# Rebalancing the depthwise-convolution taps between TensorE and VectorE, moving the recurrent branch's low-part split to GpSimd, and shifting the second layer-norm statistic on TensorE

A Trainium2 kernel in raw Bass, reviewed for correctness before it was run.

## The reference

~~~python
import math
import jax, jax.numpy as jnp
from jax import lax
import numpy as np
D_MODEL = 2048
BATCH = 1
SEQ = 256
DEPTH = 2
PLE_DIM = 256
D_A = D_MODEL // 2
A_GROUPS = 8
CONV_A_WIDTH = 31
D_B = D_MODEL // 2
RG_HEADS = 8
RG_HEAD_DIM = D_B // RG_HEADS
CONV_B_WIDTH = 4
RG_C = 8.0
SB_HEADS = 16
SB_HEAD_DIM = D_MODEL // SB_HEADS
BLOCK_Q = 128
D_FF = 4 * D_MODEL
N_EVEN = (DEPTH + 1) // 2
N_ODD = DEPTH // 2
EPS = 1e-6
D_IN_REC = 2 * D_A + 2 * D_B
kernel_name = "hybrid_conformer_rglru_stickbreaking_trunk"
def rms_norm(x, g):
    xf = x.astype(jnp.float32)
    y = xf * lax.rsqrt(jnp.mean(xf * xf, axis=-1, keepdims=True) + EPS)
    return (y * g.astype(jnp.float32)).astype(x.dtype)
def layer_norm(x, g, b):
    xf = x.astype(jnp.float32)
    mu = jnp.mean(xf, axis=-1, keepdims=True)
    var = jnp.mean(jnp.square(xf - mu), axis=-1, keepdims=True)
    y = (xf - mu) * lax.rsqrt(var + EPS)
    return (y * g.astype(jnp.float32) + b.astype(jnp.float32)).astype(x.dtype)
def causal_depthwise_conv(x, w, b):
    k_width = w.shape[0]
    out = lax.conv_general_dilated(
        x, w[:, None, :].astype(x.dtype), window_strides=(1,), padding=[(k_width - 1, 0)],
        dimension_numbers=("NWC", "WIO", "NWC"), feature_group_count=x.shape[-1])
    return out + b
def rg_lru(x, w_a, b_a, w_x, b_x, lam):
    bsz, seq, ch = x.shape
    xh = x.reshape(bsz, seq, RG_HEADS, RG_HEAD_DIM)
    r = jax.nn.sigmoid(jnp.einsum("bshi,hij->bshj", xh, w_a).reshape(bsz, seq, ch) + b_a)
    i = jax.nn.sigmoid(jnp.einsum("bshi,hij->bshj", xh, w_x).reshape(bsz, seq, ch) + b_x)
    log_a = -RG_C * r.astype(jnp.float32) * jax.nn.softplus(-lam.astype(jnp.float32))
    a = jnp.exp(log_a)
    mult = jnp.sqrt(-jnp.expm1(2.0 * log_a))
    u = mult * (i * x).astype(jnp.float32)
    def combine(c1, c2):
        a1, u1 = c1
        a2, u2 = c2
        return a1 * a2, a2 * u1 + u2
    _, h = lax.associative_scan(combine, (a, u), axis=1)
    return h.astype(x.dtype)
def conv_recurrent_mixer(hn, w_in, conv_a_w, conv_a_b, ln_a_g, ln_a_b,
                         conv_b_w, conv_b_b, w_rg_a, b_rg_a, w_rg_x, b_rg_x, rg_lambda, w_out):
    u = hn @ w_in
    a_val, a_gate, xr, gr = jnp.split(u, [D_A, 2 * D_A, 2 * D_A + D_B], axis=-1)
    ya = a_val * jax.nn.sigmoid(a_gate)
    ya = causal_depthwise_conv(ya, conv_a_w, conv_a_b)
    ya = jax.nn.silu(layer_norm(ya, ln_a_g, ln_a_b))
    xr = causal_depthwise_conv(xr, conv_b_w, conv_b_b)
    yb = rg_lru(xr, w_rg_a, b_rg_a, w_rg_x, b_rg_x, rg_lambda) * jax.nn.gelu(gr)
    return jnp.concatenate([ya, yb], axis=-1) @ w_out
def stick_breaking_attention(q, k, v):
    bsz, nh, seq, dh = q.shape
    n_blocks = seq // BLOCK_Q
    scale = 1.0 / math.sqrt(dh)
    q_blocks = q.reshape(bsz, nh, n_blocks, BLOCK_Q, dh).transpose(2, 0, 1, 3, 4)
    key_pos = jnp.arange(seq)
    def one_block(args):
        q_blk, blk_idx = args
        z = jnp.einsum("bhqd,bhkd->bhqk", q_blk, k,
                       preferred_element_type=jnp.float32) * scale
        q_pos = blk_idx * BLOCK_Q + jnp.arange(BLOCK_Q)
        mask = key_pos[None, :] < q_pos[:, None]
        log_one_minus = jnp.where(mask, -jax.nn.softplus(z), 0.0)
        key_axis = log_one_minus.ndim - 1
        tail = lax.cumsum(log_one_minus, axis=key_axis, reverse=True) - log_one_minus
        log_w = jax.nn.log_sigmoid(z) + tail
        w = jnp.where(mask, jnp.exp(log_w), 0.0)
        return jnp.einsum("bhqk,bhkd->bhqd", w.astype(v.dtype), v)
    out = lax.map(one_block, (q_blocks, jnp.arange(n_blocks)))
    return out.transpose(1, 2, 0, 3, 4).reshape(bsz, nh, seq, dh)
def stick_breaking_mixer(hn, w_qkv, w_o):
    bsz, seq, _ = hn.shape
    qkv = hn @ w_qkv
    q, k, v = jnp.split(qkv, 3, axis=-1)
    to_heads = lambda t: t.reshape(bsz, seq, SB_HEADS, SB_HEAD_DIM).transpose(0, 2, 1, 3)
    o = stick_breaking_attention(to_heads(q), to_heads(k), to_heads(v))
    o = o.transpose(0, 2, 1, 3).reshape(bsz, seq, D_MODEL)
    return o @ w_o
def squared_relu_mlp(hn, w_up, w_down):
    return jnp.square(jax.nn.relu(hn @ w_up)) @ w_down
def setup_inputs(seed: int = 0) -> dict:
    key = jax.random.key(seed)
    ks = jax.random.split(key, 32)
    f32 = jnp.float32
    nrm = lambda k, shape, fan_in: jax.random.normal(k, shape, f32) * (fan_in ** -0.5)
    gain = lambda k, shape: 1.0 + 0.05 * jax.random.normal(k, shape, f32)
    small = lambda k, shape: 0.02 * jax.random.normal(k, shape, f32)
    a_c = jax.random.uniform(ks[16], (N_EVEN, D_B), f32, 0.9, 0.999)
    a0 = a_c ** (1.0 / RG_C)
    rg_lambda = jnp.log(a0) - jnp.log1p(-a0)
    return {
        "x": jax.random.normal(ks[0], (BATCH, SEQ, D_MODEL), f32),
        "p": jax.random.normal(ks[1], (DEPTH, BATCH, SEQ, PLE_DIM), f32),
        "norm_mix_g": gain(ks[2], (DEPTH, D_MODEL)),
        "norm_mlp_g": gain(ks[3], (DEPTH, D_MODEL)),
        "norm_ple_g": gain(ks[4], (DEPTH, D_MODEL)),
        "norm_f_g": gain(ks[5], (D_MODEL,)),
        "w_in_rec": nrm(ks[6], (N_EVEN, D_MODEL, D_IN_REC), D_MODEL),
        "conv_a_w": nrm(ks[7], (N_EVEN, CONV_A_WIDTH, D_A), CONV_A_WIDTH),
        "conv_a_b": small(ks[8], (N_EVEN, D_A)),
        "ln_a_g": gain(ks[9], (N_EVEN, D_A)),
        "ln_a_b": small(ks[10], (N_EVEN, D_A)),
        "conv_b_w": nrm(ks[11], (N_EVEN, CONV_B_WIDTH, D_B), CONV_B_WIDTH),
        "conv_b_b": small(ks[12], (N_EVEN, D_B)),
        "w_rg_a": nrm(ks[13], (N_EVEN, RG_HEADS, RG_HEAD_DIM, RG_HEAD_DIM), RG_HEAD_DIM),
        "b_rg_a": small(ks[14], (N_EVEN, D_B)),
        "w_rg_x": nrm(ks[15], (N_EVEN, RG_HEADS, RG_HEAD_DIM, RG_HEAD_DIM), RG_HEAD_DIM),
        "b_rg_x": small(ks[17], (N_EVEN, D_B)),
        "rg_lambda": rg_lambda,
        "w_out_rec": nrm(ks[18], (N_EVEN, D_A + D_B, D_MODEL), D_A + D_B),
        "w_qkv": nrm(ks[19], (N_ODD, D_MODEL, 3 * D_MODEL), D_MODEL),
        "w_o_attn": nrm(ks[20], (N_ODD, D_MODEL, D_MODEL), D_MODEL),
        "w_mlp_up": nrm(ks[21], (DEPTH, D_MODEL, D_FF), D_MODEL),
        "w_mlp_down": nrm(ks[22], (DEPTH, D_FF, D_MODEL), D_FF),
        "w_ple_proj": nrm(ks[23], (DEPTH, PLE_DIM, D_MODEL), PLE_DIM),
        "w_ple_gate": nrm(ks[24], (DEPTH, D_MODEL, D_MODEL), D_MODEL),
    }
def reference(x, p, norm_mix_g, norm_mlp_g, norm_ple_g, norm_f_g, w_in_rec, conv_a_w, conv_a_b,
              ln_a_g, ln_a_b, conv_b_w, conv_b_b, w_rg_a, b_rg_a, w_rg_x, b_rg_x, rg_lambda,
              w_out_rec, w_qkv, w_o_attn, w_mlp_up, w_mlp_down, w_ple_proj, w_ple_gate):
    h = x
    for i in range(DEPTH):
        j = i // 2
        hn = rms_norm(h, norm_mix_g[i])
        if i % 2 == 0:
            mix = conv_recurrent_mixer(hn, w_in_rec[j], conv_a_w[j], conv_a_b[j], ln_a_g[j], ln_a_b[j],
                                       conv_b_w[j], conv_b_b[j], w_rg_a[j], b_rg_a[j], w_rg_x[j],
                                       b_rg_x[j], rg_lambda[j], w_out_rec[j])
        else:
            mix = stick_breaking_mixer(hn, w_qkv[j], w_o_attn[j])
        h = h + mix
        h = h + squared_relu_mlp(rms_norm(h, norm_mlp_g[i]), w_mlp_up[i], w_mlp_down[i])
        gate = jax.nn.sigmoid(rms_norm(h, norm_ple_g[i]) @ w_ple_gate[i])
        h = h + (p[i] @ w_ple_proj[i]) * gate
    return rms_norm(h, norm_f_g)
_drawn_inputs = setup_inputs
def setup_inputs(seed=0):
    import zlib
    import numpy as np
    out = dict(_drawn_inputs(seed))
    spreads = {}
    factors = {'norm_ple_g': 7.326, 'conv_a_b': 3.157, 'ln_a_b': 6.832, 'b_rg_a': 52.824, 'b_rg_x': 29.04}
    for name, (base, spread) in spreads.items():
        noise = np.random.default_rng([zlib.crc32(name.encode()), seed]).standard_normal(out[name].shape)
        drawn = base * np.exp(spread * noise) if base else spread * noise
        out[name] = __import__('jax').numpy.asarray(drawn.astype(out[name].dtype))
    for name, factor in factors.items():
        out[name] = (out[name] * factor).astype(out[name].dtype)
    return out
~~~

## The kernel before

This version passed the check below.

Parts that the change does not touch are left out, as marked.

~~~python
from contextlib import ExitStack
import concourse.bass as bass
from concourse import mybir
P = 128
D = 2048
T = 256
DA = D // 2
DB = D // 2
CA = 31
CB = 4
DH = 128
NT = D // P
NG = D // T
NRAW = 4
NSPL = 8
EPS = 1e-6
PAD_A = CA - 1
PAD_B = CB - 1
XRP = PAD_B + T + 1
ALU = mybir.AluOpType
ACT = mybir.ActivationFunctionType
F32 = mybir.dt.float32
F32R = mybir.dt.float32r
AX_X = mybir.AxisListType.X
G_REC, C_REC = 0, 2
C_RG = 16
G_GLU, C_GLU = 8, 34
G_OUTB, C_OUTB = 16, 66
G_PLE0, C_PLE0 = 24, 82
G_OUTA, C_OUTA = 32, 87
G_MLP0, C_MLP0 = 40, 103
G_GATE0, C_GATE0 = 104, 359
G_QKV, C_QKV = 112, 391
G_PLE1, C_PLE1 = 136, 487
G_OUT1, C_OUT1 = 144, 492
G_MLP1, C_MLP1 = 152, 524
G_GATE1, C_GATE1 = 216, 780
CHUNKS = 812
H_MLP0, H_GATE0, H_OUT1, H_MLP1, H_GATE1 = 0, 32, 40, 48, 80
NDG = 22
TAPS_PE = (14, 14, 14, 12)
TAPS_POOL = 12
FIRSTS = CA - TAPS_POOL
def taps_upto(pair):
    return sum(TAPS_PE[:pair])
def steps_upto(pair):
    return sum(FIRSTS + CA - n for n in TAPS_PE[:pair])
NPROD = 5
def prod_slot(pair, k):
    return (pair * TAPS_POOL + k) % NPROD
def pool_adds(pair, k):
    return pair * (TAPS_POOL - 1) + max(k, 1)
LAM_STEPS = 17
OUT_PIECES = ((0, 2), (2, 6), (6, 11), (11, 16))
SUMMED = tuple(k for k in range(C_GLU + 17, C_PLE0, 2) if (k - C_GLU - 17) % 8 < 6)
def cuts(m):
    return m - sum(1 for k in SUMMED if k < m)
def sums(m):
    return sum(1 for k in SUMMED if k < m and k % NSPL == m % NSPL)
GAIN = 0
CONV_A_W = GAIN + 7 * NT
CONV_A_B = CONV_A_W + 8 * CA
LN_G = CONV_A_B + 8
LN_B = LN_G + 8
CONV_B_W = LN_B + 8
CONV_B_B = CONV_B_W + 8 * CB
RG_BA = CONV_B_B + 8
RG_BX = RG_BA + 8
LAMBDA = RG_BX + 8
NPAR = LAMBDA + 8
def trunk(nc, xT, pT, par, w_in, w_rg_a, w_rg_x, w_out, w_qkv, w_o, w_up, w_down, w_proj, w_gate, outT):
    with ExitStack() as ctx:
        def sb(name, shape, dt=F32):
            return ctx.enter_context(nc.sbuf_tensor(name, shape, dt))
        def sem(name):
            return ctx.enter_context(nc.semaphore(name))
        raw = sb("raw", [P, NRAW, 4, 256])
        spl = sb("spl", [P, NSPL, 4, 2, 256], F32R)
        h = sb("h", [P, NT, T])
        cross = sb("cross", [P, 2, T])
        tv = sb("tv", [P, 2, T])
        nacc = sb("nacc", [P, T])
# ... lines 83 to 94 left out
        XA = sb("XA", [P, NT, 2, T], F32R)
        with nc.sbuf_tensor("glu", [P, 8, PAD_A + T], F32) as glu, \
                nc.sbuf_tensor("xrp", [P, 2, XRP], F32) as xrp, \
                nc.sbuf_tensor("rest", [P, 8 * 2 * T - 8 * (PAD_A + T) - 2 * XRP], F32) as rest, \
                nc.sbuf_tensor("rg", [P, 8, 2, T], F32) as rg:
            prod = rest[:, 0:NPROD * T].rearrange("p (k n) -> p k n", k=NPROD)
        XB = sb("XB", [P, NT, 2, T], F32R)
        with nc.sbuf_tensor("qk0", [P, 2, 2, 2, T], F32R) as qk0, nc.sbuf_tensor("v0", [P, 2, 2, T], F32R) as v0, \
                nc.sbuf_tensor("te", [P, 2, 384], F32) as te:
            pass
        pp = sb("pp", [P, NT, T])
        with nc.sbuf_tensor("wrg", [P, 2, 4, 2, 256], F32R) as wrg:
            pass
        with nc.sbuf_tensor("mlt", [P, 8, T], F32) as mlt, nc.sbuf_tensor("dec", [P, 8, T], F32) as dec:
            pass
        with nc.sbuf_tensor("y", [P, 8, T], F32) as y, nc.sbuf_tensor("y2", [P, T], F32) as y2, \
                nc.sbuf_tensor("dg", [P, NDG, P], F32) as dg, nc.sbuf_tensor("ident", [P, P], F32) as ident:
# ... lines 112 to 117 left out
        ps = ctx.enter_context(nc.psum_tensor("ps", [P, 4, 512], F32))
        Z = ctx.enter_context(nc.psum_tensor("Z", [P, 2, 512], F32))
        O = ctx.enter_context(nc.psum_tensor("O", [P, 2, 512], F32))
# ... lines 121 to 174 left out
        rg_done = sem("rg_done")
        rg_act = sem("rg_act")
        rg_vec = sem("rg_vec")
        ln_part = sem("ln_part")
# ... lines 179 to 204 left out
        ple_done = sem("ple_done")
        yb_tiles = sem("yb_tiles")
        ya_tiles = sem("ya_tiles")
        lam_abs = sem("lam_abs")
# ... lines 209 to 227 left out
        def _(sp):
# ... lines 229 to 303 left out
            for i in range(4):
                load_group(C_GLU + 8 * i, 0, w_in[0], i * 256)
                load_group(C_GLU + 8 * i + 4, 0, w_in[0], i * 256 + DA)
            half_square(C_OUTB, w_out[0], DA)
            load_ple(C_PLE0, 0)
            half_square(C_OUTA, w_out[0], 0)
# ... lines 310 to 321 left out
            load_ple(C_PLE1, 1)
            square(C_OUT1, w_o[0])
            mlp(1, C_MLP1)
            square(C_GATE1, w_gate[1])
            for q, (t0, t1) in enumerate(OUT_PIECES):
                sp.wait_ge(out_ready, q + 1)
                sp.dma_start(outT[t0 * P:t1 * P, :].rearrange("(t p) n -> p t n", p=P),
                             h[:, t0:t1, :]).then_inc(stored, 16)
            sp.wait_ge(stored, 64)
        @block.gpsimd
        def _(pool):
            pool.memset(onesD[:, :], 1.0 / D)
            pool.memset(onesA[:, :], 1.0 / DA)
            pool.memset(epsb[:, :], EPS)
            pool.memset(y2[:, 0:P], 1.0)
            pool.memset(glu[:, :, 0:PAD_A], 0.0)
            pool.memset(xrp[:, :, 0:PAD_B], 0.0)
            pool.memset(tl[:, 0, 0:P], -1.0)
            pool.memset(tl[:, 1, 0:P], 1.0).then_inc(consts_ready, 1)
            pool.wait_ge(consts_ready, 1)
            pool.affine_select(out=tl[:, 0, P:2 * P], in_=tl[:, 0, 0:P], compare_op=ALU.is_ge, fill=0.0, base=0,
                               pattern=[[-1, P]], channel_multiplier=1)
            pool.affine_select(out=ident[:, :], in_=y2[:, 0:P], compare_op=ALU.is_equal, fill=0.0, base=0,
                               pattern=[[-1, P]], channel_multiplier=1)
            pool.affine_select(out=mask[:, :], in_=tl[:, 1, 0:P], compare_op=ALU.is_gt, fill=0.0, base=0,
                               pattern=[[1, P]], channel_multiplier=-1).then_inc(consts_ready, 1)
            for n, m in enumerate(SUMMED):
                pool.wait_ge(hi_ready, m + 1)
                w = spl[:, m % NSPL, :, :, :]
                pool.tensor_tensor(w[:, :, 1, :], raw[:, m % NRAW, :, :], w[:, :, 0, :].bitcast(F32),
                                   ALU.subtract).then_inc(lo_summed[m % NSPL], 16)
                pair, turn = n // 3, n % 3
                for k in range(max(1, turn * TAPS_POOL // 3), (turn + 1) * TAPS_POOL // 3):
                    pool.wait_ge(prod_ready, pair * TAPS_POOL + k + 1)
                    o = y[:, 2 * pair, :]
                    if k == 1:
                        pool.tensor_tensor(o, prod[:, prod_slot(pair, 0), :], prod[:, prod_slot(pair, 1), :],
                                           ALU.add).then_inc(pool_step, 1)
                    else:
                        pool.wait_ge(pool_step, pool_adds(pair, k - 1))
                        pool.tensor_tensor(o, o, prod[:, prod_slot(pair, k), :], ALU.add).then_inc(pool_step, 1)
            pool.wait_ge(att_tiles, 8)
            pool.memset(tl[:, 0, 0:P], 1.0).then_inc(ident_ready, 1)
            pool.wait_ge(ident_ready, 1)
            pool.affine_select(out=tl[:, 1, 0:P], in_=tl[:, 0, 0:P], compare_op=ALU.is_equal, fill=0.0, base=0,
                               pattern=[[-1, P]], channel_multiplier=1).then_inc(ident_ready, 1)
        @block.tensor
        def _(pe):
            def hi_product(b, m, q, o, x, kt, start, tokens_out):
                c, w = slice(o * P, (o + 1) * P), spl[:, m % NSPL, :, :, :]
                if tokens_out:
                    pe.matmul(ps[:, b + o, :], x[:, kt, 0, c], w[:, q, :, :], start=start, stop=False)
                else:
                    pe.matmul(ps[:, b + o, :], w[:, q, 0, c], x[:, kt, :, :], start=start, stop=False)
            def lo_product(b, m, q, o, x, kt, stop, tokens_out):
                c, w = slice(o * P, (o + 1) * P), spl[:, m % NSPL, :, :, :]
                if tokens_out:
                    return pe.matmul(ps[:, b + o, 0:256], x[:, kt, 1, c], w[:, q, 0, :], start=False, stop=stop)
                return pe.matmul(ps[:, b + o, 0:256], w[:, q, 1, c], x[:, kt, 0, :], start=False, stop=stop)
            def chunk(b, m, it, x, kt0, first, last, tokens_out=False, releases=1):
                lo_there(pe, m, it)
                for q in range(4):
                    for o in range(2):
                        hi_product(b, m, q, o, x, kt0 + q, first and q == 0, tokens_out)
                    for o in range(2):
                        mm = lo_product(b, m, q, o, x, kt0 + q, last and q == 3, tokens_out)
                mm.then_inc(chunk_used, releases)
            def whole(g, gi, m, it, x, tiles=None):
                b = 2 * (g % 2)
                if counts(g - 1, gi):
                    pe.wait_ge(sum_ready, gi + (g - 1))
                for j in range(4):
                    if tiles is not None:
                        pe.wait_ge(*tiles[j])
                    pe.wait_ge(hi_ready, it * 8 + (m + j + 1))
                    for q in range(4):
                        for o in range(2):
                            hi_product(b, m + j, q, o, x, 4 * j + q, j == 0 and q == 0, False)
                for j in range(4):
                    lo_there(pe, m + j, it)
                    for q in range(4):
                        for o in range(2):
                            mm = lo_product(b, m + j, q, o, x, 4 * j + q, j == 3 and q == 3, False)
                    mm.then_inc(chunk_used, 1)
            def three(g, o, w, x, start, stop):
# ... lines 407 to 409 left out
                return pe.matmul(out, w[1], x[0], start=False, stop=stop, skip_group_check=True)
            def small_gemm(g, m, x, tiles, rows, mid=None):
                pe.wait_ge(sum_ready, g - 1 if g == G_GLU else g - 2 if g - G_GLU < 3 else g - 3)
                for j, row in enumerate(rows):
# ... lines 414 to 509 left out
            def mlp(g, m, x, hid, f_in, norm, u):
                first_pair(g, m, x, after_res(f_in), lambda: stats(norm), sums=g - 2 if g == G_MLP0 else None)
                with pe.Fori(1, 4) as i:
                    for s in range(2):
# ... lines 514 to 573 left out
            def after_norm(g, m, x, f_in, norm, halves=False):
                first_pair(g, m, x, after_res(f_in), lambda: stats(norm))
                with pe.Fori(1, 3 if halves else 4) as i:
                    for s in range(2):
# ... lines 578 to 597 left out
            def rg_head(pair, j):
                if j == 0:
                    pe.wait_ge(xr_tiles, pair + 1)
                if pair >= 2:
                    pe.wait_ge(rg_act, pair - 1)
                B, x = (Z, O)[pair % 2][:, j, :], XB[:, 8 + 2 * pair + j, :, :]
                for a in range(2):
                    w = wrg[:, a, pair, :, j * P:(j + 1) * P]
                    for n, (wh, xh) in enumerate(((0, 0), (0, 1), (1, 0))):
                        mm = pe.matmul(B[:, a * T:(a + 1) * T], w[:, wh, :], x[:, xh, :], start=(a == 0 and n == 0),
                                       stop=(a == 1 and n == 2), skip_group_check=True)
                mm.then_inc(rg_done, 1)
            gemm(G_REC + 2, 0, 8, 0, XA, mid=lambda: stats(0))
            gemm(G_REC + 3, 0, 12, 0, XA, releases=3)
            gemm(G_REC + 4, 0, C_REC + 16, 0, XA)
            pe.wait_ge(lo_ready, C_RG + 2)
            rg_head(0, 0)
            rg_head(0, 1)
            gemm(G_REC + 5, 0, C_REC + 20, 0, XA)
            rg_head(1, 0)
            rg_head(1, 1)
            gemm(G_REC + 6, 0, C_REC + 24, 0, XA)
            rg_head(2, 0)
            rg_head(2, 1)
            gemm(G_REC + 7, 0, C_REC + 28, 0, XA)
            rg_head(3, 0)
            rg_head(3, 1)
            def conv(pair, part, parts):
                if part == 0 and pair == 0:
                    pe.wait_ge(rg_act, 7)
                if part == 0:
                    pe.wait_ge(glu_ready, pair + 1)
                if part == 0 and pair >= 2:
                    pe.wait_ge(conv_taken, pair - 1)
                n = TAPS_PE[pair]
                for k in range(part * n // parts, (part + 1) * n // parts):
                    tap = taps_upto(pair) + k
                    pe.wait_ge(dg_ready, tap + 1)
                    pe.matmul(O[:, pair % 2, 0:256], dg[:, tap % NDG, :], glu[:, bass.ds(pair * 2 + 1, 1), k:k + T],
                              start=(k == 0), stop=(k == n - 1), skip_group_check=True).then_inc(dg_used, 1)
            rows = (0, 4, 8, 12)
            small_gemm(G_GLU, C_GLU, XA, None, rows)
            small_gemm(G_GLU + 1, C_GLU + 4, XA, None, rows)
            for c in range(1, 4):
                small_gemm(G_GLU + 2 * c, C_GLU + 8 * c, XA, None, rows, None if c == 1 else lambda: conv(c - 2, 2, 3))
                small_gemm(G_GLU + 2 * c + 1, C_GLU + 8 * c + 4, XA, None, rows, lambda: conv(c - 1, 0, 3))
                conv(c - 1, 1, 3)
            def ln_mean(n):
                pe.wait_ge(ln_part, n)
                pe.matmul(Z[:, 0, 0:256], onesA[:, :], nacc[:, :], start=True, stop=True).then_inc(ln_stat, 1)
            mids = {0: lambda: conv(2, 2, 3), 4: lambda: ln_mean(1)}
            for s in range(NG):
                if s == 6:
                    ln_mean(2)
                small_gemm(G_OUTB + s, C_OUTB + 2 * s, XB, [(yb_tiles, 1), (yb_tiles, 1)], (8, 12), mids.get(s))
                if s < 4:
                    conv(3, s, 4)
            ple(G_PLE0, C_PLE0, 0, range(8))
            for s in range(NG):
                small_gemm(G_OUTA + s, C_OUTA + 2 * s, XB, [(ya_tiles, 1), (ya_tiles, 2)], (0, 4))
            mlp(G_MLP0, C_MLP0, XA, XB, 8, 1, 0)
            after_norm(G_GATE0, C_GATE0, XA, 16, 2)
            def pair(s, i, first):
                g, m = G_QKV + 3 * s, C_QKV + 12 * s
                if first:
                    first_pair(g, m, XB, after_res(24), lambda: stats(3, columns=True))
                else:
                    gemm(g, i * 6, m, i * 3, XB)
                    gemm(g + 1, i * 6, m + 4, i * 3, XB, mid=lambda: suffix_sums(s - 1, i))
                gemm(g + 2, i * 6, m + 8, i * 3, XB, tokens_out=True,
                     mid=None if first else lambda: values(s - 1, i, (s - 1) % 2))
                scores(s, i, s)
            pair(0, 0, True)
            pair(1, 0, False)
            with pe.Fori(1, 4) as i:
                pair(0, i, False)
                pair(1, i, False)
            ple(G_PLE1, C_PLE1, 1, range(8))
            suffix_sums(7, 0)
            square(G_OUT1, C_OUT1, XA, [(att_tiles, 2 * j + 2) for j in range(4)], lambda: values(7, 0, 1))
            mlp(G_MLP1, C_MLP1, XB, XA, 32, 4, 32)
            after_norm(G_GATE1, C_GATE1, XB, 40, 5, halves=True)
            last_stats()
        @block.scalar
        def _(act):
            def copy(out, in_, scale=1.0):
                return act.activation(out, in_, ACT.Copy, scale=scale)
            def split(m, it=0):
                if m < CHUNKS:
                    act.wait_ge(raw_landed[m % NRAW], it * (16 * 8 // NRAW) + 16 * (m // NRAW + 1))
                    if counts(m - NSPL + 1, it):
                        act.wait_ge(chunk_used, it * 8 + (m - NSPL + 1))
                    copy(spl[:, m % NSPL, :, 0, :], raw[:, m % NRAW, :, :]).then_inc(hi_ready, 1)
            def period(m, it, k=4):
                for q in range(k):
                    split(m + NSPL + q, it)
# ... lines 694 to 822 left out
            def square_x(k):
                act.activation(pp[:, 4 * k:4 * k + 4, :], h[:, 4 * k:4 * k + 4, :], ACT.Square).then_inc(sq_ready, 2)
            for half in range(2):
                act.wait_ge(x_landed[half], 16)
# ... lines 827 to 843 left out
            def round_x(c):
                act.wait_ge(xr_step, c * 9 + 9)
                copy(XB[:, bass.ds(c * 2 + 8, 2), 0, :], pp[:, bass.ds(c * 2, 2), :]).then_inc(xr_hi, 1)
            def gelu_gate(c):
                act.wait_ge(gr_scaled, c + 1)
                act.activation(pp[:, bass.ds(c * 2 + 8, 2), :], tv[:, :, :], ACT.Gelu_apprx_tanh).then_inc(gr_ready, 1)
            def head_sigmoids(pair):
                act.wait_ge(rg_done, pair * 2 + 2)
                for j in range(2):
                    for a, bias in enumerate((RG_BA, RG_BX)):
                        r = act.activation(rg[:, 2 * pair + j, a, :], (Z, O)[pair % 2][:, j, a * T:(a + 1) * T],
                                           ACT.Sigmoid, bias=par_col(2 * pair + bias + j))
                r.then_inc(rg_act, 1)
            def rec_pair(c):
                m = C_REC + NSPL + 8 * c
# ... lines 859 to 891 left out
            def rg_sqrt(half):
                act.activation(small[:, 3, 0:1], epsb[:, :], ACT.Sqrt)
                act.wait_ge(rg_vec, (2, 9)[half])
                v = mlt[:, 4 * half:4 * half + 4, :]
                act.activation(v, v, ACT.Sqrt).then_inc(rg_act, 1)
            def rg_exp(half):
                act.wait_ge(lam_chain, LAM_STEPS)
                act.wait_ge(rg_act, (2, 7)[half])
                for t in range(4 * half, 4 * half + 4):
                    r = act.activation(dec[:, t, :], rg[:, t, 0, :], ACT.Exp, scale=nlamc[:, t:t + 1])
                r.then_inc(rg_act, 1)
            def rg_tanh(half):
                for t in range(4 * half, 4 * half + 4):
                    r = act.activation(mlt[:, t, :], rg[:, t, 0, :], ACT.Tanh, scale=lamc[:, t:t + 1])
                r.then_inc(rg_act, 1)
            def glu_gate(c):
                act.wait_ge(sum_ready, G_GLU + 2 * c + 2)
# ... lines 909 to 944 left out
            def tap_matrices(pair, part, parts):
                n = TAPS_PE[pair]
                for k in range(part * n // parts, (part + 1) * n // parts):
                    tap = taps_upto(pair) + k
# ... lines 949 to 960 left out
            def glu_pair(c):
                for q in range(8):
# ... lines 963 to 966 left out
                    if c == 1 and q == 4:
                        act.wait_ge(rg_vec, 12)
                        copy(XB[:, 8:16, 0, :], pp[:, 0:8, :]).then_inc(rg_act, 1)
                glu_gate(c)
            act.wait_ge(rg_vec, 11)
# ... lines 972 to 974 left out
            def ple_out(g, m, layer, units):
                for u in units:
                    if u == 0:
                        act.wait_ge(sum_ready, g)
                    act.wait_ge(*((ple_done, 7 * layer + u + 1) if u < 7 else (chunk_used, m + 5)))
                    copy(pp[:, 2 * u:2 * u + 2, :], ps[:, (g + u) % 4, :]).then_inc(sum_ready, 1)
            def ln_silu(k):
                act.wait_ge(ln_vec, 3 + k)
# ... lines 983 to 985 left out
            def ln_round(k):
                act.wait_ge(ln_act, 3 + 2 * k)
                copy(XB[:, 4 * k:4 * k + 4, 0, :], y[:, 4 * k:4 * k + 4, :]).then_inc(ln_act, 1)
            for s in range(NG):
                if s < 4:
# ... lines 991 to 993 left out
                for q in range(2):
                    split(C_OUTB + 2 * s + q + NSPL)
                    if 1 <= 2 * s + q < 7:
                        products(3, 2 * s + q - 1)
# ... lines 998 to 1010 left out
            for s in range(NG):
                period(C_OUTA + 2 * s, 0, 2)
                residual((sum_ready, G_OUTA + s + 1), None, 2 * s, 1, XA)
            mlp(G_MLP0, C_MLP0, 0, H_MLP0, 1, XB, 2, XA)
            gates(G_GATE0, C_GATE0, 0, H_GATE0, 2, 3, XB)
            def soft_abs(pr, i):
                act.wait_ge(z_ready, i * 2 + (pr + 1))
# ... lines 1018 to 1071 left out
            period(C_PLE1 + 2, 0, 3)
            out_groups(G_OUT1, C_OUT1, H_OUT1, 4, XB, {
                4: lambda: out_round(7, 0)})
            mlp(G_MLP1, C_MLP1, 32, H_MLP1, 4, XA, 5, XB)
            gates(G_GATE1, C_GATE1, 8, H_GATE1, 5, 6, None)
            last_gate(G_GATE1 + 7, 6)
        @block.vector
        def _(dve):
            def split(m, it=0):
                if m < CHUNKS and m not in SUMMED:
                    dve.wait_ge(hi_ready, it * 8 + (m + 1))
                    s = spl[:, m % NSPL, :, :, :]
                    dve.tensor_tensor(s[:, :, 1, :], raw[:, m % NRAW, :, :], s[:, :, 0, :].bitcast(F32),
                                      ALU.subtract).then_inc(lo_ready, 1)
            def split_rg(j):
                m = C_RG + j
                dve.wait_ge(hi_ready, m + 1)
                s = wrg[:, j, :, :, :]
                dve.tensor_tensor(s[:, :, 1, :], raw[:, m % NRAW, :, :], s[:, :, 0, :].bitcast(F32),
                                  ALU.subtract).then_inc(lo_ready, 1)
            def period(m, it, k=4):
                for q in range(k):
                    split(m + NSPL + q, it)
            def group(g, gi, m, it, first=False, later=0, steps={}):
# ... lines 1096 to 1103 left out
                take_sum(g, gi)
            def lo_of(X, t0, n, v):
                return dve.tensor_tensor(X[:, bass.ds(t0, n), 1, :], v, X[:, bass.ds(t0, n), 0, :].bitcast(F32),
                                         ALU.subtract)
            def take_sum(g, gi, out=None):
                b = 2 * (g % 2)
# ... lines 1110 to 1133 left out
            def res_los(f, t0, n, X):
                dve.wait_ge(res_hi, f + 1)
                for j in range(2):
                    r = dve.scalar_tensor_tensor(
                        out=X[:, bass.ds(t0 + j, 1), 1, :], in0=h[:, bass.ds(t0 + j, 1), :], scalar=gain(n, t0 + j),
                        in1=X[:, bass.ds(t0 + j, 1), 0, :].bitcast(F32), op0=ALU.mult, op1=ALU.subtract)
                r.then_inc(res_tiles, 1)
            def add_h(hidx, t0):
# ... lines 1142 to 1148 left out
            def up(g, gi, m, it, u, t0, hid, norm_n=None, first=False):
# ... lines 1150 to 1155 left out
                dve.wait_ge(up_hi, u + 1)
                lo_of(hid, t0, 2, tv[:, :, :]).then_inc(up_tiles, 1)
                dve.wait_ge(up_tiles, u + 1)
            def down(g, gi, m, it, hidx, t0, first=False, later=0, steps={}):
# ... lines 1160 to 1162 left out
            def gate(g, gi, m, it, k, f, hidx, t0, n, X, norm_n=None, first=False):
# ... lines 1164 to 1170 left out
                dve.wait_ge(gate_sig, k + 1)
                dve.tensor_tensor(tv[:, :, :], tv[:, :, :], pp[:, bass.ds(t0, 2), :], ALU.mult).then_inc(gate_mul, 1)
                dve.wait_ge(gate_mul, k + 1)
                add_h(hidx, t0)
# ... lines 1175 to 1220 left out
            def last_gate(g, f):
                for o in range(2):
# ... lines 1223 to 1231 left out
                    dve.wait_ge(half_sig, o + 1)
                    dve.tensor_tensor(v, v, pp[:, t, :], ALU.mult).then_inc(half_step, 1)
                    dve.wait_ge(half_step, 2 + o)
                    dve.tensor_tensor(h[:, t, :], h[:, t, :], v, ALU.add).then_inc(half_h, 1)
# ... lines 1236 to 1253 left out
            for half in range(2):
# ... lines 1255 to 1257 left out
                dve.tensor_tensor(s[:, :, 1, :], raw[:, 0, 2 * half:2 * half + 2, :], s[:, :, 0, :].bitcast(F32),
                                  ALU.subtract).then_inc((first_lo, lo_ready)[half], 1)
            split(1)
            for k in range(1, 4):
# ... lines 1262 to 1265 left out
            def fold_x(k):
                dve.wait_ge(sq_ready, 2 * k + 2)
                if k > 1:
                    dve.wait_ge(sq_folded, k - 1)
                dve.tensor_tensor(pp[:, 0:4, :], pp[:, 0:4, :], pp[:, 4 * k:4 * k + 4, :], ALU.add).then_inc(sq_folded, 1)
            xr = xrp[:, :, PAD_B:PAD_B + T]
            split(8)
# ... lines 1273 to 1278 left out
            dve.wait_ge(sq_folded, 3)
            dve.tensor_tensor(pp[:, 0:2, :], pp[:, 0:2, :], pp[:, 2:4, :], ALU.add).then_inc(sq_folded, 1)
            split(11)
            dve.wait_ge(sq_folded, 4)
            dve.tensor_tensor(nacc[:, :], pp[:, 0, :], pp[:, 1, :], ALU.add).then_inc(sq_folded, 12)
            def short_conv(c):
                for n in range(2 * CB):
# ... lines 1286 to 1288 left out
                    x, w = xrp[:, j, k:k + T].unsqueeze(1), par_col(t * CB + (CONV_B_W + k))
                    o = pp[:, bass.ds(t, 1), :]
                    if k == 0:
                        r = dve.tensor_scalar(o, x, w, par_col(t + CONV_B_B), ALU.mult, ALU.add)
# ... lines 1293 to 1299 left out
            def x_rest(c):
                dve.wait_ge(xr_hi, c + 1)
                lo_of(XB, c * 2 + 8, 2, pp[:, bass.ds(c * 2, 2), :]).then_inc(xr_tiles, 1)
            def gate_value(c):
                take_sum(G_REC + 1, c * 2)
# ... lines 1305 to 1371 left out
            def rg_input(half):
                dve.wait_ge(rg_act, (2, 7)[half])
                v = i_[:, part(half), :]
                dve.tensor_tensor(v, v, pp[:, part(half), :], ALU.mult).then_inc(rg_vec, 1)
            def rg_decay(half):
                dve.wait_ge(rg_act, (4, 9)[half])
                d = dec[:, part(half), :]
                dve.tensor_tensor(r_[:, part(half), :], d, d, ALU.mult).then_inc(rg_vec, 1)
# ... lines 1380 to 1384 left out
            def rg_drive(half):
                dve.wait_ge(rg_act, (5, 10)[half])
                dve.wait_ge(rg_vec, (3, 9)[half])
                v = i_[:, part(half), :]
# ... lines 1389 to 1394 left out
            def rg_out(half):
                dve.wait_ge(rg_vec, (5, 11)[half])
                dve.tensor_tensor(pp[:, part(half), :], r_[:, part(half), :],
                                  pp[:, 4 * half + 8:4 * half + 12, :], ALU.mult).then_inc(rg_vec, 1)
            rec_pair(3)
            split(C_REC + NSPL + 28)
# ... lines 1401 to 1434 left out
            split(C_GLU + NSPL + 4)
            glu_gate(0, lambda: split(C_GLU + NSPL + 5))
            split(C_GLU + NSPL + 6)
            split(C_GLU + NSPL + 7)
            def conv(pair, q):
                a = pair % 2 * T
                first, second = Z[:, 0, a:a + T], Z[:, 1, a:a + T]
                base, on_pe = steps_upto(pair), TAPS_PE[pair]
                def seconds(n):
                    return n * (CA - on_pe) // FIRSTS
# ... lines 1445 to 1454 left out
                    if seconds(n + 1) > seconds(n):
                        j = seconds(n)
                        x = glu[:, 2 * pair + 1, on_pe + j:on_pe + j + T]
                        w = par_col(pair * (2 * CA) + (CONV_A_W + CA + on_pe + j))
                        if j == 0:
                            r = dve.tensor_scalar(second, x, w, par_col(pair * 2 + (1 + CONV_A_B)), ALU.mult, ALU.add)
                        else:
                            n0 = max(k for k in range(n) if seconds(k + 1) > seconds(k))
                            dve.wait_ge(conv_step, base + n0 + 1 + j)
                            r = dve.scalar_tensor_tensor(out=second, in0=x, scalar=w, in1=second,
                                                         op0=ALU.mult, op1=ALU.add)
                        r.then_inc(conv_step, 1)
                if q == 7:
                    dve.wait_ge(conv_step, steps_upto(pair + 1))
            def conv_end(pair):
                dve.wait_ge(dg_used, taps_upto(pair + 1))
                a = pair % 2 * T
                dve.tensor_copy(y[:, 2 * pair + 1, :], Z[:, 1, a:a + T]).then_inc(conv_mixed, 1)
                dve.wait_ge(pool_step, pool_adds(pair, TAPS_POOL - 1))
                first = y[:, 2 * pair, :]
                dve.tensor_tensor(first, first, Z[:, 0, a:a + T], ALU.add).then_inc(conv_mixed, 1)
                dve.wait_ge(conv_mixed, 2 * pair + 2)
                second = y[:, 2 * pair + 1, :]
                dve.tensor_tensor(second, second, O[:, pair % 2, 0:256], ALU.add).then_inc(conv_taken, 1)
                dve.wait_ge(conv_taken, pair + 1)
                for t in (2 * pair, 2 * pair + 1):
                    if t == 0:
                        continue
                    a = y[:, 0, :] if t == 1 else nacc[:, :]
                    if t > 1:
                        dve.wait_ge(ln_sum, t - 1)
                    r = dve.tensor_tensor(nacc[:, :], a, y[:, t, :], ALU.add)
                    r.then_inc(*((ln_sum, 1) if t < 7 else (ln_part, 1)))
            def glu_pair(c):
                for q in range(8):
                    conv(c - 1, q)
                    split(C_GLU + NSPL + 8 * c + q)
                    if q == 3:
                        glu_value(c)
                        if c >= 2:
                            conv_end(c - 2)
                    if c == 1 and q == 6:
                        dve.wait_ge(rg_act, 11)
                        lo_of(XB, 8, 8, pp[:, 0:8, :]).then_inc(yb_tiles, 1)
                glu_gate(c)
            for c in range(1, 4):
                glu_pair(c)
            def add_small(g, m, t0):
                dve.wait_ge(chunk_used, m + 2)
                ht = h[:, bass.ds(t0, 2), :]
                dve.tensor_tensor(ht, ht, ps[:, g % 4, :].rearrange("p (o n) -> p o n", o=2), ALU.add).then_inc(sum_ready, 1)
            def tree(out):
                dve.tensor_tensor(dec[:, 0:4, :], dec[:, 0:4, :], dec[:, 4:8, :], ALU.add).then_inc(ln_sum, 1)
                dve.wait_ge(ln_sum, 7)
                dve.tensor_tensor(dec[:, 0:2, :], dec[:, 0:2, :], dec[:, 2:4, :], ALU.add).then_inc(ln_sum, 1)
                dve.wait_ge(ln_sum, 8)
                dve.tensor_tensor(out, dec[:, 0, :], dec[:, 1, :], ALU.add).then_inc(ln_part, 1)
            for s in range(NG):
                for q in range(2):
                    if s < 4:
                        conv(3, 2 * s + q)
                    if s == 6 and q == 0:
                        dve.wait_ge(ln_act, 2)
                        dve.reciprocal(nacc[:, :], nacc[:, :]).then_inc(ln_vec, 1)
                        dve.wait_ge(ln_vec, 2)
                        for k in range(2):
                            yk = y[:, 4 * k:4 * k + 4, :]
                            dve.tensor_tensor(yk, yk, bcast(nacc[:, :], 4), ALU.mult).then_inc(ln_vec, 1)
                    split(C_OUTB + 2 * s + q + NSPL)
                    if s == 4 and q == 0:
                        dve.wait_ge(ln_stat, 1)
                        dve.tensor_tensor(y[:, :, :], y[:, :, :], bcast(Z[:, 0, 0:256], 8), ALU.subtract).then_inc(ln_vec, 1)
                        dve.wait_ge(ln_act, 1)
                        tree(nacc[:, :])
                add_small(G_OUTB + s, C_OUTB + 2 * s, 2 * s)
                if s == 1:
                    conv_end(2)
                if s == 3:
                    conv_end(3)
            for k in range(2):
                dve.wait_ge(ln_act, 4 + 2 * k)
                lo_of(XB, 4 * k, 4, y[:, 4 * k:4 * k + 4, :]).then_inc(ya_tiles, 1)
            period(C_PLE0, 0, 5)
            dve.wait_ge(ln_vec, 4)
            clear(1)
            for s in range(NG):
# ... lines 1541 to 1544 left out
                residual(8 + s, 2 * s, 1, XA)
            mlp(G_MLP0, C_MLP0, 0, H_MLP0, 1, XB, 16, 2, XA)
            gates(G_GATE0, C_GATE0, 0, 24, H_GATE0, 2, 3, XB)
            z = Z[:, :, 0:384]
            def keep_earlier_keys(done):
# ... lines 1550 to 1558 left out
            def soft_rest(pr, i):
                dve.wait_ge(soft_hi, i * 2 + (pr + 1))
                dve.tensor_tensor(ws[:, :, 1, :], tl[:, :, :], ws[:, :, 0, :].bitcast(F32),
                                  ALU.subtract).then_inc(soft_split, 1)
            def weights_cut(pr, i):
                dve.wait_ge(logw_ready, i * 2 + (pr + 1))
# ... lines 1565 to 1568 left out
            def weights_rest(pr, i):
                dve.wait_ge(w_hi, i * 2 + (pr + 1))
                dve.tensor_tensor(ws[:, :, 1, :], tl[:, :, :], ws[:, :, 0, :].bitcast(F32),
                                  ALU.subtract).then_inc(w_split, 1)
            def out_rest(pr, i):
                dve.wait_ge(o_hi, i * 2 + (pr + 1))
                lo_of(XA, i * 4 + 2 * pr, 2, O[:, :, 0:256]).then_inc(att_tiles, 1)
            def qkv(part, s, i, first=False):
                g, m = G_QKV + 3 * s + part, C_QKV + 12 * s + 4 * part
# ... lines 1578 to 1602 left out
                X = vv[s] if part == 2 else qk[s][:, part, :, :, :]
                lo_of(X, 0, 2, tv[:, :, :]).then_inc(qk_split, 1)
                dve.wait_ge(qk_split, i * 6 + (3 * s + part + 1))
            for s in range(2):
# ... lines 1607 to 1618 left out
            period(C_PLE1 + 2, 0, 3)
            out_groups(G_OUT1, C_OUT1, H_OUT1, 32, 4, XB, {
                4: lambda: out_rest(7, 0)})
            mlp(G_MLP1, C_MLP1, 32, H_MLP1, 4, XA, 40, 5, XB)
            gates(G_GATE1, C_GATE1, 8, 48, H_GATE1, 5, 6, None)
            last_gate(G_GATE1 + 7, 55)
# ... lines 1625 to 1634 left out
def kernel(x, p, norm_mix_g, norm_mlp_g, norm_ple_g, norm_f_g, w_in_rec, conv_a_w, conv_a_b, ln_a_g, ln_a_b,
# ... lines 1636 to 1652 left out
    aps = {k: nc.dram_tensor(f"in_{k}", v.shape, mybir.dt.from_np(v.dtype), kind="ExternalInput").ap()
           for k, v in ins.items()}
    out = nc.dram_tensor("outT", (D, T), F32, kind="ExternalOutput").ap()
# ... lines 1656 to 1659 left out
~~~

## The change

The change relieves TensorE and ScalarE by giving fewer of each odd tile's 31 convolution taps to diagonal matmuls, so VectorE accumulates the rest in PSUM. In exchange VectorE no longer computes the low parts of `XB[:, 8:16]`. GpSimd does that in two halves after its third and sixth summed chunks, and TensorE waits for each half separately. The second layer-norm statistic matmul moves into the middle of output group 6, so that group's first chunk need not wait for it.

~~~diff
--- before.py
+++ after.py
@@ -37,9 +37,9 @@
 G_GATE1, C_GATE1 = 216, 780
 CHUNKS = 812
 H_MLP0, H_GATE0, H_OUT1, H_MLP1, H_GATE1 = 0, 32, 40, 48, 80
 NDG = 22
-TAPS_PE = (14, 14, 14, 12)
+TAPS_PE = (13, 12, 12, 11)
 TAPS_POOL = 12
 FIRSTS = CA - TAPS_POOL
 def taps_upto(pair):
     return sum(TAPS_PE[:pair])
@@ -359,8 +359,13 @@
                                            ALU.add).then_inc(pool_step, 1)
                     else:
                         pool.wait_ge(pool_step, pool_adds(pair, k - 1))
                         pool.tensor_tensor(o, o, prod[:, prod_slot(pair, k), :], ALU.add).then_inc(pool_step, 1)
+                if n in (2, 5):
+                    t = 4 * (n // 3)
+                    pool.wait_ge(rg_act, 11)
+                    pool.tensor_tensor(XB[:, t + 8:t + 12, 1, :], pp[:, t:t + 4, :],
+                                       XB[:, t + 8:t + 12, 0, :].bitcast(F32), ALU.subtract).then_inc(yb_tiles, 1)
             pool.wait_ge(att_tiles, 8)
             pool.memset(tl[:, 0, 0:P], 1.0).then_inc(ident_ready, 1)
             pool.wait_ge(ident_ready, 1)
             pool.affine_select(out=tl[:, 1, 0:P], in_=tl[:, 0, 0:P], compare_op=ALU.is_equal, fill=0.0, base=0,
@@ -644,13 +649,11 @@
                 conv(c - 1, 1, 3)
             def ln_mean(n):
                 pe.wait_ge(ln_part, n)
                 pe.matmul(Z[:, 0, 0:256], onesA[:, :], nacc[:, :], start=True, stop=True).then_inc(ln_stat, 1)
-            mids = {0: lambda: conv(2, 2, 3), 4: lambda: ln_mean(1)}
+            mids = {0: lambda: conv(2, 2, 3), 4: lambda: ln_mean(1), 6: lambda: ln_mean(2)}
             for s in range(NG):
-                if s == 6:
-                    ln_mean(2)
-                small_gemm(G_OUTB + s, C_OUTB + 2 * s, XB, [(yb_tiles, 1), (yb_tiles, 1)], (8, 12), mids.get(s))
+                small_gemm(G_OUTB + s, C_OUTB + 2 * s, XB, [(yb_tiles, 1), (yb_tiles, 2)], (8, 12), mids.get(s))
                 if s < 4:
                     conv(3, s, 4)
             ple(G_PLE0, C_PLE0, 0, range(8))
             for s in range(NG):
@@ -1492,11 +1495,8 @@
                     if q == 3:
                         glu_value(c)
                         if c >= 2:
                             conv_end(c - 2)
-                    if c == 1 and q == 6:
-                        dve.wait_ge(rg_act, 11)
-                        lo_of(XB, 8, 8, pp[:, 0:8, :]).then_inc(yb_tiles, 1)
                 glu_gate(c)
             for c in range(1, 4):
                 glu_pair(c)
             def add_small(g, m, t0):
~~~

## The check

The check is the build for the chip, then a run in the instruction-level simulator with its race detector on. The run must end, and the outputs must be finite and agree with the reference within bounds. The ways it can end:

A. it passes
B. a data race: two accesses to the same memory (SBUF, PSUM or DRAM) that nothing orders, a PSUM bank conflict among them
C. a semaphore race: a wait that different increments can meet, or an increment or clear that is not ordered with a wait and can change what the wait sees
D. deadlock or hang: instructions wait on each other for ever, whether the build finds the cycle, the simulator stops, or the run times out
E. NaN or inf turns up in an output or on the way
F. wrong values: finite, but they differ from the reference by more than the check allows
G. a read of memory that was never written or still holds another tile's data, or an access out of bounds
H. the build refuses the kernel: no space, an operand or instruction that the hardware rules do not allow, or a check of the builder such as low-precision accumulation
I. the chip stops the program with an error

## The review, before the run

**Convolution step counts (riskiest).** `TAPS_PE` feeds five users: `taps_upto`, `steps_upto`, TensorE's `conv`, ScalarE's `tap_matrices` and VectorE's `conv`. On VectorE the odd tile needs `CA - on_pe` steps, now 18, 19, 19 and 20. These are spread over the `FIRSTS = 31 - 12 = 19` steps of the even tile by `seconds(n) = n * (CA - on_pe) // FIRSTS`. The visible body issues at most one odd step per n: `if seconds(n + 1) > seconds(n): j = seconds(n)`, then one instruction and one `r.then_inc(conv_step, 1)`.

- Pair 0: 18 steps over 19 slots, each increase at most 1. It issues 19 + 18 = 37, as `steps_upto` says.
- Pairs 1 and 2: `seconds(n) = n`, 38 each, matching.
- Pair 3: `seconds(n) = 20n // 19`. It equals n up to `seconds(18) = 360 // 19 = 18`, and then `seconds(19) = 20`. At n = 18 it jumps by two, but only j = 18 is issued. The step j = 19, which is tap 30 (the current time step), is never emitted.

So `conv_step` ends at 37 + 38 + 38 + 38 = 151. At q = 7 VectorE executes `dve.wait_ge(conv_step, steps_upto(pair + 1))`, and `steps_upto(4)` is 152. Only VectorE's own convolution steps raise this semaphore in the code shown, and none remain, so VectorE stops there. The later `add_small` calls and `conv_end(3)` never run. TensorE then stalls on `sum_ready` or `ln_part`, and nothing reaches the output.

The old tuple's smallest entry was 12, giving 19 odd steps, exactly the limit. Ten lines of this function are not shown, but the single `if` and its single increment are. Without the final wait, tap 30 would still be lost.

**TensorE taps and the `dg` ring.** There are 48 taps instead of 54, with 22 slots. Both engines index through `taps_upto`, and a ring of 22 over shorter pairs makes slot reuse less tight. `conv_end` waits for `taps_upto(pair + 1)` in `dg_used`, which matches TensorE's one increment per tap. Safe.

**GpSimd split of XB.** `SUMMED` has 12 entries, three per pair. n = 2 is chunk 55 and n = 5 is chunk 63, so `t` is 0 and 4, covering `XB[:, 8:12]` and `XB[:, 12:16]`. GpSimd waits `rg_act` 11. That count is 4 sigmoids, 2 exps, 2 tanhs, 2 square roots and the copy of the high parts. The copy itself follows `rg_vec` 12, so both `pp[:, 0:8]` and the recurrent data aliased under XB are finished with. ScalarE issues that copy at q = 4 of the same pair, so no cycle arises.

**`yb_tiles`.** GpSimd is the only incrementer, twice. The waits are 1 for rows 8 to 11 and 2 for rows 12 to 15. The next visible writer of `pp[:, 0:8]` is `ple_out`, which follows TensorE work issued after those waits. Safe.

**Dtypes.** Output goes to an F32R tile in SBUF and the high part is bitcast to F32, the same form GpSimd already uses on `spl`. No PSUM operand. Safe.

**`ln_mean(2)` in the middle of group 6.** It needs `ln_part` 2, from VectorE's `tree` at s = 4. Group 6's first chunk is 78, split at s = 2, and its bank needs only the sum from s = 2. Bank `Z[:, 0]` was read by the mean subtraction before the squares that lead to `ln_part` 2. It is a different bank from the open `ps` group. No new cycle or conflict.

**Least trusted place.** VectorE's `conv(3, 7)`, where the interleave can place 19 odd steps and the count demands 20.

A 2%, B 2%, C 1%, D 91%, E 0.5%, F 2%, G 0.5%, H 0.5%, I 0.5%.

Forecast: D.

## The result

The version deadlocked.

~~~text
DeadlockException: Deadlock detected!
simulate(): machine quiescent with 12 timeline(s) still parked — deadlock:
  core 0 I-12962: parked on SemWait { wait: SyncWait { sync_type: semaphore, id: 155, ant_name: Some("conv_step"), wait_mode: sem_ge_imm, wait_value: Some(152), wait_reg: None }, receive_overhead_ns: 11 }
  core 0 I-15765: parked on DeviceAcquire { device: Engine { engine: Pool, component: WAIT_STAGE }, role: OTHER, parts: DeviceParts { mask: 65535, mode: 0 } }
  core 0 I-1719: parked on SemWait { wait: SyncWait { sync_type: semaphore, id: 194, ant_name: Some("att_tiles"), wait_mode: sem_ge_imm, wait_value: Some(8), wait_reg: None }, receive_overhead_ns: 35 }
  core 0 I-1721: parked on DeviceAcquire { device: Engine { engine: Pool, component: WAIT_STAGE }, role: OTHER, parts: DeviceParts { mask: 65535, mode: 0 } }
  core 0 I-266: parked on SemWait { wait: SyncWait { sync_type: semaphore, id: 105, ant_name: Some("lo_ready"), wait_mode: sem_ge_imm, wait_value: Some(70), wait_reg: None }, receive_overhead_ns: 0 }
  core 0 I-3491: parked on DeviceAcquire { device: Engine { engine: PE, component: WAIT_STAGE }, role: OTHER, parts: DeviceParts { mask: 65535, mode: 0 } }
  core 0 I-3491: parked on SemWait { wait: SyncWait { sync_type: semaphore, id: 171, ant_name: Some("ln_part"), wait_mode: sem_ge_imm, wait_value: Some(1), wait_reg: None }, receive_overhead_ns: 29 }
  core 0 I-3493: parked on DeviceAcquire { device: Engine { engine: PE, component: WAIT_STAGE }, role: OTHER, parts: DeviceParts { mask: 65535, mode: 0 } }
  core 0 I-9687: parked on SemWait { wait: SyncWait { sync_type: semaphore, id: 174, ant_name: Some("ln_vec"), wait_mode: sem_ge_imm, wait_value: Some(1), wait_reg: None }, receive_overhead_ns: 8 }
  core 0 I-9689: parked on DeviceAcquire { device: Engine { engine: Activation, component: WAIT_STAGE }, role: OTHER, parts: DeviceParts { mask: 65535, mode: 0 } }
  The program has branches, so an instruction said to be still to come may never run.
  Core 0: DVE is stuck at I-12962 (EventSemaphore, just before kernel.py:1087): conv_step (Sem155) is 151 and must be >= 152. Everything found on this core that adds to it has run; DVE I-12960 (TensorScalarPtr, kernel.py:1467) is the last in program order.
  Core 0: ACT is stuck at I-9687 (Activation, kernel.py:1005): ln_vec (Sem174) is 0 and must be >= 1. DVE I-12980 (TensorTensor, kernel.py:1526) would add 1, but comes 10 instructions after I-12962, where DVE is stuck; 3 more instructions would add to it.
[cut]
~~~

## The repair

A later version passed the same check. Against the failing version:

~~~diff
--- before.py
+++ after.py
@@ -32,19 +32,19 @@
 G_GATE0, C_GATE0 = 104, 359
 G_QKV, C_QKV = 112, 391
 G_PLE1, C_PLE1 = 136, 487
 G_OUT1, C_OUT1 = 144, 492
 G_MLP1, C_MLP1 = 152, 524
 G_GATE1, C_GATE1 = 216, 780
 CHUNKS = 812
 H_MLP0, H_GATE0, H_OUT1, H_MLP1, H_GATE1 = 0, 32, 40, 48, 80
 NDG = 22
-TAPS_PE = (13, 12, 12, 11)
+TAPS_PE = (13, 12, 12, 12)
 TAPS_POOL = 12
 FIRSTS = CA - TAPS_POOL
 def taps_upto(pair):
     return sum(TAPS_PE[:pair])
 def steps_upto(pair):
     return sum(FIRSTS + CA - n for n in TAPS_PE[:pair])
 NPROD = 5
 def prod_slot(pair, k):
     return (pair * TAPS_POOL + k) % NPROD
~~~

## Why

**Fault.** `TAPS_PE = (13, 12, 12, 11)` gives the last pair 11 taps on TensorE. That leaves `CA - on_pe` = 31 - 11 = 20 taps of its odd tile for VectorE. VectorE spreads these over the `FIRSTS = CA - TAPS_POOL` = 19 steps of the even tile with `return n * (CA - on_pe) // FIRSTS`.

The emitter allows one odd step per even step: `if seconds(n + 1) > seconds(n):` takes `j = seconds(n)` and ends in a single `r.then_inc(conv_step, 1)`. With 20 steps, `seconds(18)` = 360 // 19 = 18 and `seconds(19)` = 20. At n = 18 the count rises by two, but only j = 18 is issued. Step j = 19, which is tap 11 + 19 = 30, never exists.

**The count.** `steps_upto(4)` = 4 × 50 - 48 = 152. The steps issued are 19 + 18, 19 + 19, 19 + 19 and 19 + 19, together 151. The tool reports the same pair of numbers: "conv_step (Sem155) is 151 and must be >= 152. Everything found on this core that adds to it has run".

**Order of events.** VectorE reaches the wait at the end of `conv(3, 7)`, in trip s = 3, q = 1 of the `G_OUTB` loop: `dve.wait_ge(conv_step, steps_upto(pair + 1))`. Only VectorE raises `conv_step` in the printed code, and it has no step left. This is one wait that nothing can meet; the engines named below starve behind it.

- Later in VectorE's order stand that trip's `add_small`, `conv_end(3)`, and at s = 4 the mean subtraction that increments `ln_vec`. ScalarE waits for `ln_vec` 1; the tool puts that increment, I-12980, ten instructions after the stuck I-12962.
- `conv_end(3)` would raise `ln_part` for tile 7. TensorE, past `conv(3, 3, 4)`, is in `ln_mean(1)`, the mid of group s = 4, and waits for `ln_part` 1.
- GpSimd has finished its `SUMMED` loop and waits at `pool.wait_ge(att_tiles, 8)`, which belongs to the later attention layer.

**Repair.** The only changed line sets the last entry to 12. VectorE's odd share becomes 19, `seconds(n)` equals n, and j runs from 0 to 18, covering taps 12 to 30. TensorE takes taps 0 to 11. `steps_upto(4)` becomes 200 - 49 = 151 and 151 steps are issued.

This is a cure and not a silenced wait: all 31 taps are computed again, and the version passed the same check, values included. The limit itself is still unwritten in the printed code. Any entry below `TAPS_POOL` would exceed 19 odd steps.

The GpSimd split of `XB`, the `yb_tiles` waits of 1 and 2, and the move of `ln_mean(2)` into `mids` had nothing to do with the fault. They stand unchanged in the version that passed.

**Not settled.** The line that waits for `lo_ready` 70 is not printed, so its path back to VectorE is not traced here. Dropping the final wait would still leave out tap 30; not run. Whether the rebalancing gains time is not shown.

## On a chip

A chip would hang too: VectorE would wait for a `conv_step` value that no instruction produces, and the run would end in a timeout. This rests on the code's count of increments and on the Trainium skill, "Debugging Trainium Hangs", which lists an unsatisfiable set of semaphore waits among the causes of a kernel hang. No chip run is shown.

## The review in hindsight

The review was right in cause, place and numbers. The deciding step was to evaluate the interleave at its end for each entry of the tuple: "At n = 18 it jumps by two, but only j = 18 is issued." It then set the 151 increments against `steps_upto(4)` = 152, and the tool reported exactly those values. Comparing with the old tuple, whose smallest entry of 12 gave "exactly the limit", showed why the earlier version had passed. Ten lines of the function were left out; the review rested on the single `if` and its single increment, and said so.

It left open whether TensorE would stop on `sum_ready` or `ln_part`; the run shows `ln_part` 1, in `ln_mean(1)`.

One supporting remark cannot be checked in full from the printed lines, and nothing turned on it. It says a ring of 22 "over shorter pairs makes slot reuse less tight". The slot is `tap % NDG` with a running tap number, so a slot is reused 22 taps later whatever the length of a pair; shorter pairs spread those 22 taps over more of the schedule, which does loosen reuse. What keeps ScalarE from overwriting a slot of `dg` too early is not in the printed lines.

## What to carry to other kernels

When work is interleaved by `n * total // slots` with an `if` that emits at most one item per slot, check that the total does not exceed the slots. Past that limit the floor rises by two or more somewhere and at least one item is dropped without any message at that point. When a tuning constant changes, count the increments actually issued for each entry and compare them with the closed formula used in the wait, down to the last entry. If a constant sits exactly at such a limit, as 12 did here, an assertion next to it would state the bound.
